# A change to a kernel

A Trainium2 kernel in Tile. Each change is traced through the code before it is run; then its result is given, and at the end why.

## The reference

~~~python
import jax, jax.numpy as jnp
from jax import lax
import numpy as np
D_MODEL = 1024
BATCH = 1
SEQ = 1024
DEPTH = 1
CHUNK = 64
EPS = 1e-6
N_BRANCH = 2
CONV_DIM = D_MODEL
CONV_WIDTH = 3
SSM_EXPAND = 2
D_SSM = SSM_EXPAND * D_MODEL
SSM_HEAD_DIM = 64
SSM_HEADS = D_SSM // SSM_HEAD_DIM
SSM_GROUPS = 8
SSM_STATE = 128
SSM_CONV_WIDTH = 4
SSM_CONV_DIM = D_SSM + 2 * SSM_GROUPS * SSM_STATE
DT_MIN = 1e-3
DT_MAX = 1e-1
D_FF = 4 * D_MODEL
N_MOD = 6
kernel_name = "hybrid_shortconv_ssd_gated_trunk"
def proj_sizes():
    return (N_BRANCH * D_MODEL,
            CONV_DIM, CONV_DIM, CONV_DIM,
            D_SSM,
            SSM_CONV_DIM,
            SSM_HEADS)
def rms_norm(x, w):
    xf = x.astype(jnp.float32)
    y = xf * lax.rsqrt(jnp.mean(xf * xf, axis=-1, keepdims=True) + EPS)
    return (y * w.astype(jnp.float32)).astype(x.dtype)
def causal_depthwise_conv(x, w):
    k = w.shape[0]
    return lax.conv_general_dilated(
        x, w[:, None, :].astype(x.dtype), window_strides=(1,), padding=((k - 1, 0),),
        dimension_numbers=('NWC', 'WIO', 'NWC'), feature_group_count=x.shape[-1])
def ssd_scan(x, a, b, c):
    bsz, seqlen, h, p = x.shape
    g, n = b.shape[-2:]
    r = h // g
    nc = seqlen // CHUNK
    def to_chunks(t):
        return jnp.moveaxis(t.reshape(bsz, nc, CHUNK, *t.shape[2:]), 1, 0)
    xs = (to_chunks(x.reshape(bsz, seqlen, g, r, p)),
          to_chunks(a.reshape(bsz, seqlen, g, r)),
          to_chunks(b), to_chunks(c))
    tril = jnp.tril(jnp.ones((CHUNK, CHUNK), dtype=bool))[None, :, :, None, None]
    def step(state, inp):
        xq, aq, bq, cq = inp
        a_cum = jnp.cumsum(aq, axis=1)
        seg = a_cum[:, :, None] - a_cum[:, None, :]
        decay = jnp.exp(jnp.where(tril, seg, -jnp.inf))
        scores = jnp.einsum('btgn,bsgn->btsg', cq, bq)
        y_diag = jnp.einsum('btsg,btsgr,bsgrp->btgrp', scores, decay, xq)
        y_off = jnp.einsum('btgn,bgrpn->btgrp', cq, state) * jnp.exp(a_cum)[..., None]
        to_end = jnp.exp(a_cum[:, -1:] - a_cum)
        new_state = (state * jnp.exp(a_cum[:, -1])[..., None, None]
                     + jnp.einsum('bsgn,bsgr,bsgrp->bgrpn', bq, to_end, xq))
        return new_state, y_diag + y_off
    state0 = jnp.zeros((bsz, g, r, p, n), jnp.float32)
    _, y = lax.scan(step, state0, xs)
    return jnp.moveaxis(y, 0, 1).reshape(bsz, seqlen, h, p)
def mixer_sublayer(u, w_in, conv_w, ssm_conv_w, ssm_conv_b, dt_bias, a_log, d_skip,
                   ssm_norm_w, w_conv_out, w_ssm_out, w_o):
    bsz, seqlen, _ = u.shape
    proj = u @ w_in
    split_at = [int(v) for v in np.cumsum(proj_sizes())[:-1]]
    gl, cb, cc, cx, z, xbc, dt = jnp.split(proj, split_at, axis=-1)
    y_conv = cb * causal_depthwise_conv(cc * cx, conv_w)
    p_conv = y_conv @ w_conv_out
    xbc = jax.nn.silu(causal_depthwise_conv(xbc, ssm_conv_w) + ssm_conv_b.astype(xbc.dtype))
    xbc = xbc.astype(jnp.float32)
    xs, bs, cs = jnp.split(xbc, [D_SSM, D_SSM + SSM_GROUPS * SSM_STATE], axis=-1)
    xs = xs.reshape(bsz, seqlen, SSM_HEADS, SSM_HEAD_DIM)
    bs = bs.reshape(bsz, seqlen, SSM_GROUPS, SSM_STATE)
    cs = cs.reshape(bsz, seqlen, SSM_GROUPS, SSM_STATE)
    dt = jax.nn.softplus(dt.astype(jnp.float32) + dt_bias.astype(jnp.float32))
    a = -jnp.exp(a_log.astype(jnp.float32))
    y = ssd_scan(xs * dt[..., None], dt * a, bs, cs)
    y = y + d_skip.astype(jnp.float32)[:, None] * xs
    y = y.reshape(bsz, seqlen, D_SSM) * jax.nn.silu(z.astype(jnp.float32))
    yg = y.reshape(bsz, seqlen, SSM_GROUPS, D_SSM // SSM_GROUPS)
    yg = yg * lax.rsqrt(jnp.mean(yg * yg, axis=-1, keepdims=True) + EPS)
    y = (yg.reshape(bsz, seqlen, D_SSM) * ssm_norm_w.astype(jnp.float32)).astype(u.dtype)
    p_ssm = y @ w_ssm_out
    g_conv, g_ssm = jnp.split(jax.nn.sigmoid(gl), 2, axis=-1)
    merged = g_conv * p_conv + g_ssm * p_ssm
    return merged @ w_o
def setup_inputs(seed: int = 0) -> dict:
    key = jax.random.key(seed)
    ks = jax.random.split(key, 24)
    d_proj = sum(proj_sizes())
    f32 = jnp.float32
    def nrm(k, shape, scale):
        return jax.random.normal(k, shape, f32) * scale
    dt0 = jnp.exp(jax.random.uniform(ks[10], (DEPTH, SSM_HEADS), f32,
                                     np.log(DT_MIN), np.log(DT_MAX)))
    dt_bias = dt0 + jnp.log(-jnp.expm1(-dt0))
    return {
        "x": nrm(ks[0], (BATCH, SEQ, D_MODEL), 1.0),
        "c": nrm(ks[1], (BATCH, D_MODEL), 1.0),
        "w_ada": nrm(ks[2], (DEPTH, D_MODEL, N_MOD * D_MODEL), 0.5 * D_MODEL ** -0.5),
        "b_ada": nrm(ks[3], (DEPTH, N_MOD * D_MODEL), 0.02),
        "ln1": 1.0 + nrm(ks[4], (DEPTH, D_MODEL), 0.1),
        "ln2": 1.0 + nrm(ks[5], (DEPTH, D_MODEL), 0.1),
        "w_in": nrm(ks[6], (DEPTH, D_MODEL, d_proj), D_MODEL ** -0.5),
        "conv_w": nrm(ks[7], (DEPTH, CONV_WIDTH, CONV_DIM), CONV_WIDTH ** -0.5),
        "ssm_conv_w": nrm(ks[8], (DEPTH, SSM_CONV_WIDTH, SSM_CONV_DIM), SSM_CONV_WIDTH ** -0.5),
        "ssm_conv_b": nrm(ks[9], (DEPTH, SSM_CONV_DIM), 0.01),
        "dt_bias": dt_bias,
        "a_log": jnp.log(jax.random.uniform(ks[11], (DEPTH, SSM_HEADS), f32, 1.0, 16.0)),
        "d_skip": 1.0 + nrm(ks[12], (DEPTH, SSM_HEADS), 0.1),
        "ssm_norm_w": 1.0 + nrm(ks[13], (DEPTH, D_SSM), 0.1),
        "w_conv_out": nrm(ks[14], (DEPTH, CONV_DIM, D_MODEL), CONV_DIM ** -0.5),
        "w_ssm_out": nrm(ks[15], (DEPTH, D_SSM, D_MODEL), D_SSM ** -0.5),
        "w_o": nrm(ks[16], (DEPTH, D_MODEL, D_MODEL), D_MODEL ** -0.5),
        "w_up": nrm(ks[17], (DEPTH, D_MODEL, D_FF), D_MODEL ** -0.5),
        "w_down": nrm(ks[18], (DEPTH, D_FF, D_MODEL), D_FF ** -0.5),
        "final_norm": 1.0 + nrm(ks[19], (D_MODEL,), 0.1),
    }
def reference(x, c, w_ada, b_ada, ln1, ln2, w_in, conv_w, ssm_conv_w, ssm_conv_b,
              dt_bias, a_log, d_skip, ssm_norm_w, w_conv_out, w_ssm_out, w_o,
              w_up, w_down, final_norm):
    bsz = x.shape[0]
    c_act = jax.nn.silu(c)
    for i in range(DEPTH):
        mod = (c_act @ w_ada[i] + b_ada[i]).reshape(bsz, N_MOD, D_MODEL)[:, :, None, :]
        shift1, scale1, gate1 = mod[:, 0], mod[:, 1], mod[:, 2]
        shift2, scale2, gate2 = mod[:, 3], mod[:, 4], mod[:, 5]
        u = rms_norm(x, ln1[i]) * (1.0 + scale1) + shift1
        mix = mixer_sublayer(u, w_in[i], conv_w[i], ssm_conv_w[i], ssm_conv_b[i], dt_bias[i],
                             a_log[i], d_skip[i], ssm_norm_w[i], w_conv_out[i],
                             w_ssm_out[i], w_o[i])
        x = x + gate1 * mix
        u2 = rms_norm(x, ln2[i]) * (1.0 + scale2) + shift2
        hid = jnp.square(jax.nn.relu(u2 @ w_up[i]))
        x = x + gate2 * (hid @ w_down[i])
    return rms_norm(x, final_norm)
_drawn_inputs = setup_inputs
def setup_inputs(seed=0):
    import zlib
    import numpy as np
    out = dict(_drawn_inputs(seed))
    spreads = {}
    factors = {'ssm_conv_b': 8.0, 'd_skip': 7.332, 'ssm_norm_w': 3.407}
    for name, (base, spread) in spreads.items():
        noise = np.random.default_rng([zlib.crc32(name.encode()), seed]).standard_normal(out[name].shape)
        drawn = base * np.exp(spread * noise) if base else spread * noise
        out[name] = __import__('jax').numpy.asarray(drawn.astype(out[name].dtype))
    for name, factor in factors.items():
        out[name] = (out[name] * factor).astype(out[name].dtype)
    return out
~~~

## The kernel

This version passes the check below. Parts that the changes do not touch are left out, as marked.

~~~python
import contextlib
import concourse.bass as bass
import concourse.tile as tile
from concourse import mybir
from concourse.masks import make_identity, make_upper_triangular
F32 = mybir.dt.float32
F32R = mybir.dt.float32r
I32 = mybir.dt.int32
AF = mybir.ActivationFunctionType
ALU = mybir.AluOpType
PSUM = bass.MemoryType.PSUM
DRAM = bass.MemoryType.DRAM
P = 128
T = 1024
H = 512
KT = 8
NH = 32
NG = 8
NC_ = 8
EPS = 1e-6
RSQRT_SEED = 0x5F3759DF
NYE = 4
PARTS = ((0, 512, (1, 4, 6)), (512, 256, (1, 3, 4, 6)), (768, 256, (2, 5)))
LN1, LN2, FNORM = 0, 8, 16
CONVW = 24
SCW = CONVW + 24
SCB = SCW + 128
SNW = SCB + 32
BADA = SNW + 16
DSK = BADA + 48
NPAR = DSK + 16
def hybrid_trunk(tc, xT, par, hrows, crow, wada1, wada2, win, wdt, wco, wso, wo, wup, wdn, out):
    nc = tc.nc
    pe, act, dve, pool, sp = nc.tensor, nc.scalar, nc.vector, nc.gpsimd, nc.sync
    def tt(o, a, b, op, eng=dve):
        return eng.tensor_tensor(out=o, in0=a, in1=b, op=op)
    def stt(o, a, s, b, op0, op1):
        return dve.scalar_tensor_tensor(out=o, in0=a, scalar=s, in1=b, op0=op0, op1=op1)
    def tsc(o, a, s1, s2, op0, op1, eng=dve):
        return eng.tensor_scalar(out=o, in0=a, scalar1=s1, scalar2=s2, op0=op0, op1=op1)
    hs = [slice(0, H), slice(H, T)]
    cp = tc.alloc_tile_pool(name="const", bufs=1)
    wp = tc.alloc_tile_pool(name="weights", bufs=4)
    dp = tc.alloc_tile_pool(name="scratch", bufs=1, space=DRAM)
    cp2 = tc.alloc_tile_pool(name="const2", bufs=1, side="right")
    mm = tc.alloc_tile_pool(name="mm", bufs=4, space=PSUM)
    prm = cp.tile([P, NPAR], F32, name="prm")
    ident = cp.tile([P, P], F32, name="ident")
    tri = cp.tile([P, P], F32, name="tri")
    ones = cp.tile([P, P], F32, name="ones")
    onec = cp.tile([P, P], F32R, name="onec")
    mcol = cp.tile([P, 48], F32, name="mcol")
    s1c = cp.tile([P, 8], F32, name="s1c")
    s2c = cp.tile([P, 8], F32, name="s2c")
    g1c = cp.tile([P, 8], F32, name="g1c")
    cp.tile([P, 24], F32, name="lpad")
    dcs = cp2.tile([P, 64], F32, name="dc")
    rp = tc.alloc_tile_pool(name="rpad", bufs=1, side="right")
    rp.tile([P, 24], F32, name="rpad")
    gl_d = dp.tile([16, P, T], F32, name="gl_d")
    y_d = dp.tile([16, P, T], F32, name="y_d")
    at_d = dp.tile([8, P, T], F32, name="at_d")
    s_d = dp.tile([8, P, T], F32, name="s_d")
    ac_d = dp.tile([NH, T], F32, name="ac_d")
    ssq_d = dp.tile([NG, T], F32, name="ssq_d")
    rst_d = dp.tile([NG, T], F32, name="rst_d")
    x1_d = dp.tile([8, P, T], F32, name="x1_d")
    hid_d = dp.tile([32, P, T], F32, name="hid_d")
    z_d = dp.tile([16, P, T], F32, name="z_d")
    yc_d = dp.tile([8, P, T], F32, name="yc_d")
    def load_raw(src):
        raw = wp.tile([P, T], F32, name="wraw", bufs=3)
        sp.dma_start(raw, src)
        return raw
    def load_w(src, raw=None, eng=dve):
        if raw is None:
            raw = load_raw(src)
        hi = wp.tile([P, T], F32R, name="whi")
        act.copy(hi, raw)
        lo = wp.tile([P, T], F32R, name="wlo")
        tt(lo, raw, hi.bitcast(F32), ALU.subtract, eng=eng)
        return hi, lo
    def split(hi, lo, src):
        act.copy(hi, src)
        tt(lo, src, hi.bitcast(F32), ALU.subtract)
    def shift_split(hi, lo, src, col):
        act.activation(hi, src, AF.Identity, bias=col)
        return stt(lo, src, col, hi.bitcast(F32), ALU.add, ALU.subtract)
    last_mm = [None]
    def mm3(outs, wh, wl, xh, xl, start, stop):
        for o, h_, l_ in zip(outs, xh, xl):
            pe.matmul(o, lhsT=wh, rhs=h_, start=start, stop=False)
            pe.matmul(o, lhsT=wh, rhs=l_, start=False, stop=False)
        for o, h_ in zip(outs, xh):
            last_mm[0] = pe.matmul(o, lhsT=wl, rhs=h_, start=False, stop=stop)
    def proj(w, xh, xl, nk=KT, base=0, halves=(0, 1), width=H):
        wh, wl = w
        ps = [mm.tile([P, H], F32, name="mm")[:, :width] for _ in halves]
        for k in range(nk):
            c0 = base + k * P
            mm3(ps, wh[:, c0:c0 + P], wl[:, c0:c0 + P], [xh[k][h] for h in halves], [xl[k][h] for h in halves],
                k == 0, k == nk - 1)
        return ps
    def gtile(g):
        return 40 + 6 * g
    def tops_of(x4, c2, dc):
        t11, t12, t21, t22 = x4
        tt(t11, t12, t11, ALU.subtract)
        stt(t12, t22, dc, t12, ALU.add, ALU.subtract)
        stt(t22, t22, c2, t11, ALU.add, ALU.subtract)
        stt(t21, t21, c2, t22, ALU.add, ALU.subtract)
        return t11, t22, t12, t21
    def strassen_pair(tp_, w0, w1, X, evac):
        a, b, c, d = [mm.tile([P, H], F32, name="mm") for _ in range(4)]
        r0, r1 = load_raw(w0), load_raw(w1)
        k1, k2 = hs
        def prod(o, w, i, x, first, last):
            for k in range(4):
                s_ = slice(i * H + k * P, i * H + k * P + P)
                for j, (l_, r_) in enumerate(((w[0], x[k][0]), (w[0], x[k][1]), (w[1], x[k][0]))):
                    last_mm[0] = pe.matmul(o, lhsT=l_[:, s_], rhs=r_, start=first and k == j == 0,
                                           stop=k == 3 and j == 2, skip_group_check=True)
        def wsplit(src, n=T):
            hi = wp.tile([P, T], F32R, name="whi")[:, :n]
            act.copy(hi, src)
            lo = wp.tile([P, T], F32R, name="wlo")[:, :n]
            tt(lo, src, hi.bitcast(F32), ALU.subtract)
            return hi, lo
        wa = wsplit(r0)
        s12 = tp_.tile([P, T], F32, name="s12", bufs=1)
        s34 = tp_.tile([P, T], F32, name="s34", bufs=1)
        tt(s12[:, k1], r1[:, k1], r1[:, k2], ALU.add)
        tt(s12[:, k2], s12[:, k1], r0[:, k1], ALU.subtract)
        w12 = wsplit(s12)
        tt(s34[:, k1], r0[:, k1], r1[:, k1], ALU.subtract)
        tt(s34[:, k2], r0[:, k2], s12[:, k2], ALU.subtract)
        w34 = wsplit(s34)
        wb = wsplit(r1[:, k2], H)
        cu, cq, cy = [tp_.tile([P, H], F32, name=n) for n in ("cu", "cq", "cy")]
        prod(a, wa, 0, X["11"], True, False)
        act.copy(cu, a)
        prod(b, w12, 1, X["T2"], True, True)
        tt(cu, b, cu, ALU.add)
        prod(c, w12, 0, X["T1"], True, False)
        tt(cq, c, cu, ALU.add)
        prod(d, w34, 0, X["T3"], True, False)
        tt(cq, d, cq, ALU.add)
        evac(1, 1, cq)
        prod(a, wa, 1, X["21"], False, True)
        evac(0, 0, a)
        prod(c, w34, 1, X["22"], False, True)
        tt(cy, c, cu, ALU.add)
        evac(0, 1, cy)
        prod(d, wb, 0, X["T4"], False, True)
        tt(cu, d, cu, ALU.add)
        evac(1, 0, cu)
    def rsqrt_eps(tp, src, scale, shape, tag):
        if shape[1] <= 8:
            n = shape[1]
            a = tp.tile([P, 32], F32, name=tag)
            m, r, t = a[:, 0:n], a[:, n:2 * n], a[:, 2 * n:3 * n]
        else:
            m, r, t = [tp.tile(shape, F32, name=tag + i) for i in "mrt"]
# ... lines 164 to 166 left out
        for _ in range(3):
            tt(t, r, r, ALU.mult)
            stt(t, t, -0.5, m, ALU.mult, ALU.mult)
            stt(r, t, 1.5, r, ALU.add, ALU.mult)
        return r
    class Stats:
        def __init__(self, tp, pp, eng, nsum, tag=0, width=H):
            self.tp, self.pp, self.eng, self.nsum, self.tag, self.w = tp, pp, eng, nsum, tag, width
            self.n = 0
        def cols(self, sq, first, last):
            if first:
                self.st = self.pp.tile([P, H], F32, name="st")
            for j in range(self.w // P):
                pe.matmul(self.st[:, j:j + 1], lhsT=sq[:, j * P:j * P + P], rhs=ones[:, 0:1],
                          start=first and j == 0, stop=last, skip_group_check=True)
        def add(self, src):
            n, self.n = self.n, self.n + 1
            acc = self.nsum and n == 0
            s_ = self.tp.tile([P, H], F32, name="sacc" if acc else f"ssq{self.tag}", bufs=2)[:, :self.w]
            act.activation(s_, src, AF.Square)
            if acc:
                self.acc = s_
            elif n < self.nsum:
                self.last_add = tt(self.acc, self.acc, s_, ALU.add, eng=self.eng)
                if n == self.nsum - 1:
                    self.cols(self.acc, True, n == 7)
            else:
                self.cols(s_, n == 0, n == 7)
            if n == 7:
                st = self.st
                nb = self.w // P
                r = rsqrt_eps(self.tp, st[:, 0:nb], 1.0 / T, [P, nb], "nst")
                dg = self.tp.tile([P, 4, P], F32, name="sdg", bufs=1)[:, 0:nb, :]
                self.dg = tt(dg, ident.unsqueeze(1).broadcast_to([P, nb, P]), r.unsqueeze(2).broadcast_to([P, nb, P]), ALU.mult)
                self.rb = self.pp.tile([P, H], F32, name="st")[:, :self.w]
                pe.matmul(self.rb, lhsT=ones, rhs=dg.rearrange("p j t -> p (j t)"), start=True, stop=True)
    d0 = tc.alloc_tile_pool(name="dtc", bufs=1, side="right")
    dt_t = d0.tile([P, NC_, NH], F32, name="dt_t")
    de_t = d0.tile([P, NC_, NH], F32, name="de_t")
    acum = d0.tile([P, NC_, NH], F32, name="acum")
    edec = d0.tile([P, NC_, NH], F32, name="edec")
    hw = d0.tile([P, 128], F32, name="hw")
    hb = d0.tile([P, 64], F32, name="hb")[:, 0:32]
    z2 = d0.tile([P, NC_ * NH], F32, name="z2")
    up = tc.alloc_tile_pool(name="u", bufs=1, side="right")
    uh = [[up.tile([P, H], F32R, name=f"uh{k}{h}") for h in (0, 1)] for k in range(KT)]
    ul = [[up.tile([P, H], F32R, name=f"ul{k}{h}") for h in (0, 1)] for k in range(KT)]
    cbp = tc.alloc_tile_pool(name="cbp", bufs=1)
    glp = tc.alloc_tile_pool(name="glp", bufs=2)
    xk = {k: tc.alloc_tile_pool(name=f"xk{k}", bufs=1) for k in (3, 2, 1, 0)}
    p0x = tc.alloc_tile_pool(name="p0x", bufs=1)
    p0 = tc.alloc_tile_pool(name="p0", bufs=2)
    ps0 = tc.alloc_tile_pool(name="ps0", bufs=2, space=PSUM)
    cb = cbp.tile([P, T], F32, name="cb")
    ct = glp.tile([P, T], F32, name="ct", tag="glt")
# ... lines 222 to 224 left out
    make_upper_triangular(nc, tri, val=1.0, diag=True)
    crw = glp.tile([1, T], F32, name="crw", tag="glt")
    sp.dma_start(crw, crow)
    sp.dma_start(prm, par)
    for h in (0, 1):
        ps = mm.tile([P, H], F32, name="mm")
        pe.matmul(ps, lhsT=ones[0:1, :], rhs=crw[:, hs[h]], start=True, stop=True)
        act.activation(ct[:, hs[h]], ps, AF.Tanh, scale=0.5)
        stt(cb[:, hs[h]], ct[:, hs[h]], 1.0, ps, ALU.add, ALU.mult)
    xt = [[xk[k % 4].tile([P, H], F32, name=f"x{k}{h}") for h in (0, 1)] for k in range(KT)]
    wa = {}
    def load_ada(j):
        for q in (1, 0):
            wa[j, q] = p0.tile([P, T], F32, name="wada", bufs=8)
            sp.dma_start(wa[j, q], wada1[j, :, q])
# ... lines 240 to 247 left out
    raws.append(p0.tile([P, T], F32, name='wx', bufs=1))
    sp.dma_start(raws[3], win[3])
    wps = mm.tile([P, H], F32, name="mm")
    def gemv(w_, o):
        return dve.tensor_tensor_reduce(out=w_, in0=w_, in1=cb, scale=0.5, scalar=prm[:, BADA + o:BADA + o + 1],
                                        op0=ALU.mult, op1=ALU.add, accum_out=mcol[:, o:o + 1])
    def warm(n, x_):
        for _ in range(n):
            pe.matmul(wps, lhsT=ones, rhs=x_, start=True, stop=True)
    warm(4, xt[0][0])
    st = ps0.tile([P, H], F32, name="st")
    for h in (0, 1):
        acc = None
        for k in range(KT):
            sq = p0.tile([P, H], F32, name="ssq" if k else "sacc", bufs=4 if k else 2)
# ... lines 263 to 273 left out
    for h in (0, 1):
        dg = p0.tile([P, 4, P], F32, name="sdg", bufs=1)
        rdy = tt(dg, ident.unsqueeze(1).broadcast_to([P, 4, P]),
                 r[:, 4 * h:4 * h + 4].unsqueeze(2).broadcast_to([P, 4, P]), ALU.mult)
        ps = ps0.tile([P, H], F32, name="st")
        pe.matmul(ps, lhsT=ones, rhs=dg.rearrange("p j t -> p (j t)"), start=True, stop=True)
        rb = p0x.tile([P, H], F32, name=f"rb{h}")
        rbc = act.copy(rb, ps)
        rbs.append(rb)
    ws = []
    sps = [[None, None] for _ in range(4)]
    for h in (0, 1):
        for f in range(4):
            pl, nm = (mm, "mm") if f < 2 else (ps0, ("sx", "st")[h])
            sps[f][h] = pl.tile([P, H], F32, name=nm)
# ... lines 289 to 310 left out
    def gl_evac(f, ps):
        t = glp.tile([P, T], F32, name="glt")
        for h in (0, 1):
            act.activation(t[:, hs[h]], ps[h], AF.Tanh, scale=0.5)
        act.dma_start(gl_d[f], t)
# ... lines 316 to 319 left out
    ws = [load_w(win[f]) for f in (4, 5)]
    tks, X = [], {n: [] for n in ("11", "21", "22", "T1", "T2", "T3", "T4")}
    dc1 = dcs[:, 8:12]
    tt(dc1, mcol[:, 4:8], mcol[:, 0:4], ALU.subtract)
    for k in range(4):
        tks.append(tc.alloc_tile_pool(name=f"tk{k}", bufs=1, side="right", reuse_waits="tile"))
        with tc.issue_after(rdy.ins):
            ts4 = tops_of(xt[k] + xt[k + 4], mcol[:, 4 + k:5 + k], dc1[:, k:k + 1])
        for i, t in enumerate(ts4):
            o = [tks[-1].tile([P, H], F32R, name=f"t{i}{j}") for j in (0, 1)]
# ... lines 330 to 337 left out
    p0d = tc.alloc_tile_pool(name="p0d", bufs=1, reuse_waits="tile")
    wdr = p0d.tile([P, KT, NH], F32, name="wdr")
    sp.dma_start(wdr, wdt)
    wd = p0d.tile([P, KT, 2 * NH], F32R, name="wd")
    act.copy(wd[:, :, 0:NH], wdr)
    tt(wd[:, :, NH:2 * NH], wdr, wd[:, :, 0:NH].bitcast(F32), ALU.subtract)
    dtT = p0d.tile([2 * NH, T], F32, name="dtT", tag="dact")
    for h in (0, 1):
        ps = ps0.tile([P, H], F32, name="st")
# ... lines 347 to 350 left out
    sel = p0d.tile([2 * NH, NH], F32, name="sel")
    tt(sel, ident[:2 * NH, 0:NH], ident[:2 * NH, NH:2 * NH], ALU.add)
    ps = ps0.tile([P, H], F32, name="st")
# ... lines 354 to 359 left out
    pe1 = tc.alloc_tile_pool(name="pe1", bufs=2, reuse_waits="tile")
    gem = iter(range(32))
    def gemvs(n):
        for _, i in zip(range(n), gem):
            w_ = pe1.tile([P, T + 32], F32, name="wv", bufs=1)[:, 0:T]
            pool.dma_start(w_, wada2[i])
            gemv(w_, 16 + i)
    def as3(a):
        return a.rearrange("p (c h) -> p c h", c=NC_)
    def dt_chain():
        dc_ = pe1.tile([P, T + 32], F32, name="wv", bufs=1)
# ... lines 371 to 392 left out
    for f in range(6, 16, 2):
        ts_ = [glp.tile([P, T], F32, name="glt") for _ in (0, 1)]
        def gl_ev(i, h, src):
            act.activation(ts_[i][:, hs[h]], src, AF.Tanh, scale=0.5)
# ... lines 397 to 403 left out
    for g in range(NG):
        ts_ = [glp.tile([P, T], F32, name="glt") for _ in (0, 1)]
        def z_ev(i, h, src):
            t = ts_[i][:, hs[h]]
            act.activation(t, src, AF.Tanh, scale=0.5)
            stt(t, t, 1.0, src, ALU.add, ALU.mult)
# ... lines 410 to 415 left out
    def taps(o, v, f):
        w0 = CONVW + 3 * f
        act.mul(o, v[:, 2:2 + T], prm[:, w0 + 2:w0 + 3])
        for j in (1, 0):
            stt(o, v[:, j:j + T], prm[:, w0 + j:w0 + j + 1], o, ALU.mult, ALU.add)
    for f0 in range(0, NYE, 2):
        ys_ = []
        for f in (f0, f0 + 1):
            y = glp.tile([P, T], F32, name="glt")
            v = pe1.tile([P, T + 32], F32, name="wv", bufs=1)
            pool.memset(v[:, 0:2], 0.0)
            keep = {}
            def v_ev(i, h, src):
                if (i, h) == (1, 1):
                    keep[0] = src
                elif (i, h) == (0, 0):
                    act.copy(y[:, hs[0]], src)
                else:
                    tt(v[:, 2 + H * h:2 + H * h + H], src, keep[0] if h else y[:, hs[0]], ALU.mult)
# ... lines 435 to 437 left out
        def y_ev(i, h, src):
            tt(ys_[i][:, hs[h]], src, ys_[i][:, hs[h]], ALU.mult)
# ... lines 440 to 443 left out
    for p_ in reversed(tks):
        p_.release()
    p0e = tc.alloc_tile_pool(name="p0e", bufs=1, reuse_waits="tile")
    ps1 = tc.alloc_tile_pool(name="ps1", bufs=2, space=PSUM)
    with tc.issue_after(last_mm[0].ins):
        strict = p0e.tile([P, P], F32, name="strict")
        tsc(strict, tri, -1.0, 1.0, ALU.mult, ALU.add)
        ps = ps1.tile([P, H], F32, name="st")
        pe.matmul(ps[:, :C2], lhsT=tri, rhs=z2, start=True, stop=True)
        act.copy(acum.rearrange("p c h -> p (c h)"), ps[:, :C2])
        ps = ps1.tile([P, H], F32, name="st")
        pe.matmul(ps[:, :C2], lhsT=strict, rhs=z2, start=True, stop=True)
        pe.matmul(ps[:, C2:2 * C2], lhsT=ones, rhs=z2, start=True, stop=True)
        v = p0e.tile([P, C2], F32, name="v")
# ... lines 458 to 460 left out
        acT = p0e.tile([NH, T], F32, name="acT", tag="dact")
        for h in (0, 1):
            ps = ps1.tile([P, H], F32, name="st")
# ... lines 464 to 471 left out
    p2g = [tc.alloc_tile_pool(name=f"p2g{i}", bufs=1, reuse_waits="tile") for i in (0, 1)]
    p2 = tc.alloc_tile_pool(name="p2", bufs=2, reuse_waits="tile")
    p2t = tc.alloc_tile_pool(name="p2t", bufs=2, reuse_waits="tile")
    pcf = tc.alloc_tile_pool(name="pcf", bufs=2, reuse_waits="tile")
    psA = tc.alloc_tile_pool(name="psA", bufs=2, space=PSUM)
    psB = tc.alloc_tile_pool(name="psB", bufs=1, space=PSUM)
    psC = tc.alloc_tile_pool(name="psC", bufs=1, space=PSUM)
    def xbc_tile(win_i, ci, dst):
        ps = proj(load_w(win[win_i]), uh, ul)
        raw = p2t.tile([P, T + 3], F32, name="raw")
# ... lines 482 to 484 left out
        a = p2t.tile([P, T], F32, name="cacc")
# ... lines 486 to 491 left out
    def proj_group(g):
        pg = p2g[g % 2]
        xs = pg.tile([P, 2, T], F32, name="xs")
        bf = pg.tile([P, T], F32, name="bf")
        cf = pg.tile([P, T], F32, name="cf")
        b = gtile(g)
        xbc_tile(b + 0, 2 * g, xs[:, 0, :])
        xbc_tile(b + 1, 2 * g + 1, xs[:, 1, :])
        xbc_tile(b + 2, 16 + g, bf)
        xbc_tile(b + 3, 24 + g, cf)
        return xs, bf, cf
    def ssd_group(g, xs, bf, cf, prev):
        state = None
        for c in range(NC_):
            cs = slice(c * P, c * P + P)
            acb = p2.tile([P, 4, P], F32, name="acb")
            sp.dma_start(acb, ac_d[4 * g:4 * g + 4, cs].partition_broadcast(P))
            A = psA.tile([P, 512], F32, name="A")
# ... lines 510 to 513 left out
            smk = p2.tile([P, P], F32, name="smk")
            tt(smk, A[:, 0:P], tri, ALU.mult)
            xd = p2.tile([P, 4, 64], F32, name="xd")
            xq = A[:, 128:384].rearrange("p (r k) -> p r k", r=4)
            tt(xd, xq, dt_t[:, c, 4 * g:4 * g + 4].unsqueeze(2).broadcast_to([P, 4, 64]), ALU.mult)
            if c < NC_ - 1:
                bt = p2.tile([P, P], F32, name="bt")
                act.copy(bt, A[:, 384:512])
                xe = p2.tile([P, 4, 64], F32, name="xe")
                tt(xe, xq, de_t[:, c, 4 * g:4 * g + 4].unsqueeze(2).broadcast_to([P, 4, 64]), ALU.mult)
            seg = p2.tile([P, 4, P], F32, name="seg")
# ... lines 525 to 529 left out
            Bk = psB.tile([P, 512], F32, name="B")
# ... lines 531 to 535 left out
            if c > 0:
# ... lines 537 to 540 left out
                ebc = p2.tile([P, 2, P], F32, name="ebc")
                for q in (0, 1):
                    act.activation(ebc[64 * q:64 * q + 64], acb[64 * q:64 * q + 64, q::2, :], AF.Exp)
                t1 = p2.tile([P, 2, P], F32, name="t1")
# ... lines 545 to 552 left out
            if c < NC_ - 1:
                C = psC.tile([P, H], F32, name="C")[:, 0:256]
                last = pe.matmul(C, lhsT=bt, rhs=xe.rearrange("p r k -> p (r k)"), start=True, stop=True)
                ns = p2.tile([P, 4, 64], F32, name="state")
# ... lines 557 to 565 left out
            if c == 5:
                zs = [p2.tile([P, T], F32, name="zs") for _ in (0, 1)]
# ... lines 568 to 576 left out
    def finish(prev, last):
# ... lines 578 to 581 left out
        for h in (0, 1):
            sqh, sql = [p2.tile([P, H], F32R, name=n, bufs=1) for n in ("sqh", "sql")]
            split(sqh, sql, zs[0][:, hs[h]])
            row = p2.tile([1, H], F32, name="row", bufs=1)
            ps = psC.tile([P, H], F32, name="C")
# ... lines 587 to 591 left out
    def rstd(i):
        sq = p2.tile([32, P], F32, name="sq", bufs=1)
        sp.dma_start(sq, ssq_d[4 * i:4 * i + 4].rearrange("g (c t) -> (g c) t", t=P))
        r = rsqrt_eps(p2, sq, 1.0 / 1024.0, [32, P], "y")
        tsc(r, r, 0.5, None, ALU.mult, ALU.bypass)
        act.dma_start(rst_d[4 * i:4 * i + 4].rearrange("g (c t) -> (g c) t", t=P), r)
    def conv_tile(f):
        ccs = pcf.tile([P, T], F32, name="ccs")
        v = pcf.tile([P, T + 2], F32, name="vv")
# ... lines 601 to 612 left out
    def drive(gen):
        try:
            next(gen)
            return None
        except StopIteration as e:
            return e.value
# ... lines 619 to 629 left out
    yy = tc.alloc_tile_pool(name="yy", bufs=8, side="right", reuse_waits="tile")
    yc = []
    for f in range(8):
        ccs = pcf.tile([P, T], F32, name="ccs")
        sp.dma_start(ccs, yc_d[f])
        y = yy.tile([P, 2, T], F32R, name="ys")
# ... lines 636 to 640 left out
    gp = tc.alloc_tile_pool(name="gp", bufs=3, side="right", reuse_waits="tile")
    gen = ssd_group(NG - 1, *cur, prev)
    prev = None
    for f in range(8):
        drive(gen)
        gt = gp.tile([P, T], F32, name="gt")
        sp.dma_start(gt, gl_d[f])
        ps = proj(load_w(wco[f]), ych, ycl)
# ... lines 649 to 652 left out
    p4 = tc.alloc_tile_pool(name="p4", bufs=2, side="right", reuse_waits="tile")
    mh = [[None, None] for _ in range(8)]
    ml = [[None, None] for _ in range(8)]
    at = [[None, None] for _ in range(8)]
    for b in range(4):
        yh, yl = [], []
        for k in range(4):
            kk = 4 * b + k
            if k % 2 == 0:
                rb_ = p4.tile([P, T], F32, name="rb", bufs=1)
                sp.dma_start(rb_, rst_d[kk // 2].partition_broadcast(P))
            yr = p4.tile([P, T], F32, name="yr")
            sp.dma_start(yr, y_d[kk])
            stt(yr, yr, prm[:, SNW + kk:SNW + kk + 1], rb_, ALU.mult, ALU.mult)
            ys = yy.tile([P, 2, T], F32R, name="ys")
# ... lines 668 to 670 left out
        if b == 1:
            for p_ in (psC, psB, psA, p2, p2g[1], p2g[0]):
                p_.release()
            sl = tc.alloc_tile_pool(name="slots", bufs=17, reuse_waits="tile")
            p5 = tc.alloc_tile_pool(name="p5", bufs=2, side="right", reuse_waits="tile")
        for f in range(8):
            if f % 2 == 0:
                w = load_w(wso[b, f // 2])
            if b == 0:
# ... lines 680 to 683 left out
                gt = gp.tile([P, T], F32, name="gt")
# ... lines 685 to 689 left out
            if b > 1:
                gt = gp.tile([P, T], F32, name="gt")
                sp.dma_start(gt, gl_d[8 + f])
            if b == 2:
                pc = p5.tile([P, T], F32, name="pc")
                sp.dma_start(pc, at_d[f])
            ps = proj(w, yh, yl, nk=4, base=(f % 2) * 512)
            for h in (0, 1):
                if b == 1:
                    at[f][h] = sl.tile([P, H], F32, name=f"s{h}")
# ... lines 700 to 706 left out
                if b == 3:
# ... lines 708 to 710 left out
                    mh[f][h] = sl.tile([P, H], F32R, name=f"s{h}")
                    ml[f][h] = sl.tile([P, H], F32R, name=f"s{h}")
# ... lines 713 to 718 left out
    xp = tc.alloc_tile_pool(name="x1", bufs=1, side="right", reuse_waits="tile")
    p6 = tc.alloc_tile_pool(name="p6", bufs=2, side="right", reuse_waits="tile")
    tp = tc.alloc_tile_pool(name="tops", bufs=1, reuse_waits="tile")
    pst = tc.alloc_tile_pool(name="pst", bufs=2, space=PSUM)
    x1 = [[None, None] for _ in range(8)]
    u2 = [[None, None] for _ in range(8)]
    for h in (0, 1):
        st = Stats(p6, pst, pool, 7)
        for f in range(8):
            x_ = xp.tile([P, H], F32, name=f"x{f}{h}")
            sp.dma_start(x_, xT[f, :, hs[h]])
            ps, = proj(load_w(wo[f]), mh, ml, halves=(h,))
            stt(x_, ps, g1c[:, f:f + 1], x_, ALU.mult, ALU.add)
            x1[f][h] = x_
            st.add(x_)
            act.dma_start(x1_d[f, :, hs[h]], x_)
        for k in range(8):
            x_ = x1[k][h]
            stt(x_, x_, s2c[:, k:k + 1], st.rb, ALU.mult, ALU.mult)
            u2[k][h] = [sl.tile([P, H], F32R, name=f"s{h}") for _ in (0, 1)]
            shift_split(*u2[k][h], x_, mcol[:, 24 + k:25 + k])
    u2h, u2l = [[[u2[k][h][i] for h in (0, 1)] for k in range(8)] for i in (0, 1)]
    ws = [load_w(wup[i]) for i in range(4)]
    for h in (0, 1):
        for i in range(4):
            ps, = proj(ws[i], u2h, u2l, halves=(h,))
            r = p6.tile([P, H], F32, name="hid0", bufs=3)
            act.activation(r, ps, AF.Relu)
            act.activation(r, r, AF.Square)
            pool.dma_start(hid_d[i, :, hs[h]], r)
    X = {n: [] for n in ("11", "21", "22", "T1", "T2", "T3", "T4")}
    tt(dcs[:, 0:4], mcol[:, 28:32], mcol[:, 24:28], ALU.subtract)
    for k in range(4):
        for i, t in enumerate(tops_of(x1[k] + x1[k + 4], mcol[:, 28 + k:29 + k], dcs[:, k:k + 1])):
            o = [(sl.tile([P, H], F32R, name="s1") if i == 3 else tp.tile([P, H], F32R, name=f"t{i}{k}{j}")) for j in (0, 1)]
            split(*o, t)
            X[f"T{i + 1}"].append(o)
        X["11"].append(u2[k][0])
        X["21"].append(u2[k + 4][0])
        X["22"].append(u2[k + 4][1])
    p6.release()
    xp.release()
    ph = tc.alloc_tile_pool(name="hids", bufs=2, side="right", reuse_waits="tile")
    pe_ = tc.alloc_tile_pool(name="up", bufs=2, side="right", reuse_waits="tile")
    def load_hid(i):
        hr = ph.tile([P, T], F32, name="hr")
        pool.dma_start(hr, hid_d[i])
        return hr
    for f in range(4, 32, 2):
        hid = [pe_.tile([P, T], F32, name="hid", bufs=3) for _ in (0, 1)]
        def up_evac(i, h, src):
            r = hid[i][:, hs[h]]
            act.activation(r, src, AF.Relu)
            act.activation(r, r, AF.Square)
        strassen_pair(pe_, wup[f], wup[f + 1], X, up_evac)
        for i in (0, 1):
            st_ = pool.dma_start(hid_d[f + i], hid[i])
        if f == 24:
            with tc.issue_after(st_.ins):
                hrs = [load_hid(i) for i in range(2)]
    pe_.release()
    tp.release()
    sl.release()
    p7 = tc.alloc_tile_pool(name="p7", bufs=2, reuse_waits="tile")
    xp = tc.alloc_tile_pool(name="x2", bufs=1, reuse_waits="tile")
    x1 = [[xp.tile([P, H], F32, name=f"y{f}{h}") for h in (0, 1)] for f in range(8)]
    for b in range(8):
        hid = []
        for i in range(4):
            hr = hrs.pop(0) if hrs else load_hid(4 * b + i)
            if i < 2 and b % 2 == 0:
                t = ph.tile([P, 2, T], F32R, name="hida")
            else:
                t = p7.tile([P, 2, T], F32R, name="hid", bufs=6)
            split(t[:, 0, :], t[:, 1, :], hr)
            hid.append(t)
        hh = [[t[:, 0, hs[0]], t[:, 0, hs[1]]] for t in hid]
        hl = [[t[:, 1, hs[0]], t[:, 1, hs[1]]] for t in hid]
        if b < 7:
            for f in range(8):
                if f % 2 == 0:
                    w = load_w(wdn[b, f // 2])
                if b == 0:
                    for h in (0, 1):
                        sp.dma_start(x1[f][h], x1_d[f, :, hs[h]])
                ps = proj(w, hh, hl, nk=4, base=(f % 2) * 512)
                for h in (0, 1):
                    stt(x1[f][h], ps[h], mcol[:, 40 + f:41 + f], x1[f][h], ALU.mult, ALU.add)
        else:
            ws = [load_w(wdn[b, i]) for i in range(4)]
            for t0, tw, onpool in PARTS:
                h, o = t0 // H, t0 % H
                win_ = slice(o, o + tw)
                st = Stats(p7, pst, pool, 6, width=tw)
                xs_ = [x1[f][h][:, win_] for f in range(8)]
                for f in range(8):
                    ps, = proj(ws[f // 2], [[v[h][:, win_]] for v in hh], [[v[h][:, win_]] for v in hl],
                               nk=4, base=(f % 2) * 512, halves=(0,), width=tw)
                    stt(xs_[f], ps, mcol[:, 40 + f:41 + f], xs_[f], ALU.mult, ALU.add)
                    st.add(xs_[f])
                    if f in onpool:
                        act.mul(xs_[f], xs_[f], prm[:, FNORM + f:FNORM + f + 1])
                rbs_ = p7.tile([P, H], F32, name="ut")[:, :tw]
                act.copy(rbs_, st.rb)
                for f in range(8):
                    if f in onpool:
                        tt(xs_[f], xs_[f], rbs_, ALU.mult, eng=pool)
                    else:
                        stt(xs_[f], xs_[f], prm[:, FNORM + f:FNORM + f + 1], st.rb, ALU.mult, ALU.mult)
                    (sp if f % 2 else act).dma_start(out[f, :, t0:t0 + tw], xs_[f])
    for p_ in (pst, xp, p7, ph, rp, cp2, mm, dp, wp, cp):
        p_.release()
def kernel(**inputs):
    import numpy as np
    import concourse.bacc as bacc
    from concourse.bass_utils import run_bass_kernel_spmd
    a = {k: np.asarray(v) for k, v in inputs.items()}
    D = 1024
    def cols(v):
        v = np.asarray(v)
        return v.reshape(-1, P).T
    def tiles(w, kt=KT):
        k, f = w.shape
        return np.ascontiguousarray(w.reshape(k // P, P, f // P, P).transpose(2, 1, 0, 3)).reshape(f // P, P, k)
    def kblocks(w):
        k, f = w.shape
        r = w.reshape(k // 512, 4, P, f // 256, 2, P)
        return np.ascontiguousarray(r.transpose(0, 3, 2, 4, 1, 5)).reshape(k // 512, f // 256, P, 1024)
    x = a["x"][0]
    wada = a["w_ada"][0]
    bada = a["b_ada"][0]
    w_in = a["w_in"][0]
    par = np.concatenate([
        cols(a["ln1"][0]), cols(a["ln2"][0]), cols(a["final_norm"]),
        a["conv_w"][0].reshape(3, 8, P).transpose(2, 1, 0).reshape(P, 24),
# ... lines 854 to 858 left out
    for f in range(8):
        for base in (3072, 4096, 2048):
            order.append(w_in[:, base + 128 * f:base + 128 * f + 128])
    for g in range(8):
        order.append(w_in[:, 7168 + 256 * g:7168 + 256 * g + 256])
        order.append(w_in[:, 9216 + 128 * g:9216 + 128 * g + 128])
        order.append(w_in[:, 10240 + 128 * g:10240 + 128 * g + 128])
        order.append(w_in[:, 5120 + 256 * g:5120 + 256 * g + 256])
    adaT = wada.T.reshape(6, 8, P, D)
    arrays = {
        "xT": x.T.reshape(8, P, T),
        "par": par,
        "hrows": np.stack([a["dt_bias"][0], a["a_log"][0]]),
        "crow": a["c"],
        "wada1": adaT[0:2].transpose(1, 2, 0, 3),
        "wada2": adaT[2:].reshape(32, P, D),
        "win": tiles(np.concatenate(order, axis=1)),
        "wdt": w_in[:, 11264:].reshape(8, P, 32).transpose(1, 0, 2),
        "wco": tiles(a["w_conv_out"][0]),
        "wso": kblocks(a["w_ssm_out"][0]),
        "wo": tiles(a["w_o"][0]),
        "wup": tiles(a["w_up"][0]),
        "wdn": kblocks(a["w_down"][0]),
    }
    arrays = {f"in_{k}": np.ascontiguousarray(v) for k, v in arrays.items()}
    nc = bacc.Bacc("TRN2", target_bir_lowering=False, num_devices=1, dynamic_dma_scratch_size=4096)
    aps = [nc.dram_tensor(k, v.shape, mybir.dt.from_np(v.dtype), kind="ExternalInput").ap() for k, v in arrays.items()]
    out = nc.dram_tensor("out_T", (8, P, T), F32, kind="ExternalOutput").ap()
    with tile.TileContext(nc, schedule_with_timeline_sim=True) as tc:
        hybrid_trunk(tc, *aps, out)
    r = run_bass_kernel_spmd(nc, [arrays], core_ids=[0])
    o = r.results[0]["out_T"]
    return np.ascontiguousarray(o.reshape(D, T).T).reshape(1, T, D)
~~~

## The check

Each version is built for the chip and then run in the instruction-level simulator with its race detector on. The run must end, and the outputs must be finite and agree with the reference within bounds. A version can fail by a data race, a semaphore race, a deadlock, NaN or inf, wrong values, a read of memory that it has not written, or a refusal by the build. The simulator fills memory that was never written with NaN and refuses most reads of bytes that still belong to an earlier tile. Tile gives a tile its slot at its first write; tiles of one tag take their slots in the order in which the code first writes them, while other ready work may be reordered; a deadlock over slots is found when the kernel is built. The race detector takes semaphore waits and drains, with what follows from them, as order. Queue order serves between TensorE's matmuls and transposes, except in the row-tile case below; on another engine it does not order a compute instruction's write after an earlier compute instruction's read, whatever the distance. It also counts as data races, when nothing orders them, two engines on one PSUM bank and 32-partition quadrant, reads included; two matmuls from different row tiles of one tiling mode into one bank and quadrant; and two Pool instructions in which different Q7 cores both read or both write the same 16 partitions, the cores being counted from each operand's start partition. A wait on an engine's compute instruction covers its earlier compute instructions. Most reads of SBUF or PSUM bytes last written under another tensor's name are refused, padding included.

## Change 1, to the kernel above

~~~diff
--- before.py
+++ after.py
@@ -29,7 +29,7 @@
 BADA = SNW + 16
 DSK = BADA + 48
 NPAR = DSK + 16
-def hybrid_trunk(tc, xT, par, hrows, crow, wada1, wada2, win, wdt, wco, wso, wo, wup, wdn, out):
+def hybrid_trunk(tc, xT, par, hrows, crow, wada1, wada2, win, wdt, wco, wso, wo, wup, wdt_, wdn, out):
     nc = tc.nc
     pe, act, dve, pool, sp = nc.tensor, nc.scalar, nc.vector, nc.gpsimd, nc.sync
     def tt(o, a, b, op, eng=dve):
@@ -65,7 +65,8 @@
     ssq_d = dp.tile([NG, T], F32, name="ssq_d")
     rst_d = dp.tile([NG, T], F32, name="rst_d")
     x1_d = dp.tile([8, P, T], F32, name="x1_d")
-    hid_d = dp.tile([32, P, T], F32, name="hid_d")
+    hid_d = dp.tile([8, P, T], F32, name="hid_d")
+    op_d = dp.tile([3, 4, P, 7, H], F32, name="op_d")
     z_d = dp.tile([16, P, T], F32, name="z_d")
     yc_d = dp.tile([8, P, T], F32, name="yc_d")
     def load_raw(src):
@@ -110,7 +111,7 @@
         stt(t22, t22, c2, t11, ALU.add, ALU.subtract)
         stt(t21, t21, c2, t22, ALU.add, ALU.subtract)
         return t11, t22, t12, t21
-    def strassen_pair(tp_, w0, w1, X, evac):
+    def strassen_pair(tp_, w0, w1, X, evac, keep=True):
         a, b, c, d = [mm.tile([P, H], F32, name="mm") for _ in range(4)]
         r0, r1 = load_raw(w0), load_raw(w1)
         k1, k2 = hs
@@ -136,7 +137,7 @@
         tt(s34[:, k2], r0[:, k2], s12[:, k2], ALU.subtract)
         w34 = wsplit(s34)
         wb = wsplit(r1[:, k2], H)
-        cu, cq, cy = [tp_.tile([P, H], F32, name=n) for n in ("cu", "cq", "cy")]
+        cu, cq = [tp_.tile([P, H], F32, name=n) for n in ("cu", "cq")]
         prod(a, wa, 0, X["11"], True, False)
         act.copy(cu, a)
         prod(b, w12, 1, X["T2"], True, True)
@@ -149,6 +150,7 @@
         prod(a, wa, 1, X["21"], False, True)
         evac(0, 0, a)
         prod(c, w34, 1, X["22"], False, True)
+        cy = tp_.tile([P, H], F32, name="cy") if keep else cq
         tt(cy, c, cu, ALU.add)
         evac(0, 1, cy)
         prod(d, wb, 0, X["T4"], False, True)
@@ -738,7 +740,7 @@
             u2[k][h] = [sl.tile([P, H], F32R, name=f"s{h}") for _ in (0, 1)]
             shift_split(*u2[k][h], x_, mcol[:, 24 + k:25 + k])
     u2h, u2l = [[[u2[k][h][i] for h in (0, 1)] for k in range(8)] for i in (0, 1)]
-    ws = [load_w(wup[i]) for i in range(4)]
+    ws = [load_w(wup[24 + i]) for i in range(4)]
     for h in (0, 1):
         for i in range(4):
             ps, = proj(ws[i], u2h, u2l, halves=(h,))
@@ -758,75 +760,155 @@
         X["22"].append(u2[k + 4][1])
     p6.release()
     xp.release()
-    ph = tc.alloc_tile_pool(name="hids", bufs=2, side="right", reuse_waits="tile")
+    ph = tc.alloc_tile_pool(name="hids", bufs=3, side="right", reuse_waits="tile")
     pe_ = tc.alloc_tile_pool(name="up", bufs=2, side="right", reuse_waits="tile")
-    def load_hid(i):
-        hr = ph.tile([P, T], F32, name="hr")
-        pool.dma_start(hr, hid_d[i])
+    def stage(src):
+        hr = ph.tile([P, 2, H], F32, name="hr")
+        pool.dma_start(hr, src)
         return hr
-    for f in range(4, 32, 2):
-        hid = [pe_.tile([P, T], F32, name="hid", bufs=3) for _ in (0, 1)]
+    def stage_hid(i):
+        return stage(hid_d[i].rearrange("p (h t) -> p h t", h=2))
+    ups = [(8 * s + k, 8 * s + k + 4, s, k) for s in range(3) for k in range(4)] + [(28, 29, 3, 4), (30, 31, 3, 6)]
+    for i0, i1, s, k in ups:
+        hp = pe_.tile([P, 7, H], F32, name="hp")
         def up_evac(i, h, src):
-            r = hid[i][:, hs[h]]
+            r = hp[:, 2 * i + h, :]
             act.activation(r, src, AF.Relu)
             act.activation(r, r, AF.Square)
-        strassen_pair(pe_, wup[f], wup[f + 1], X, up_evac)
-        for i in (0, 1):
-            st_ = pool.dma_start(hid_d[f + i], hid[i])
-        if f == 24:
+        strassen_pair(pe_, wup[i0], wup[i1], X, up_evac, keep=False)
+        if s == 3:
+            for i in (0, 1):
+                pool.dma_start(hid_d[k + i], hp[:, 2 * i:2 * i + 2, :].rearrange("p h t -> p (h t)"))
+            continue
+        x11, x12, x21, x22, t1, t2, t4 = [hp[:, i, :] for i in range(7)]
+        tt(t1, x12, x11, ALU.subtract)
+        tt(x12, x22, x12, ALU.subtract)
+        tt(t2, x22, t1, ALU.subtract)
+        tt(t4, x21, t2, ALU.subtract)
+        st_ = pool.dma_start(op_d[s, k], hp)
+        if (s, k) == (2, 2):
             with tc.issue_after(st_.ins):
-                hrs = [load_hid(i) for i in range(2)]
+                hrs = [stage_hid(i) for i in range(2)]
     pe_.release()
     tp.release()
     sl.release()
-    p7 = tc.alloc_tile_pool(name="p7", bufs=2, reuse_waits="tile")
+    op = tc.alloc_tile_pool(name="ops", bufs=5, reuse_waits="tile")
     xp = tc.alloc_tile_pool(name="x2", bufs=1, reuse_waits="tile")
+    ds = tc.alloc_tile_pool(name="ds", bufs=4, side="right", reuse_waits="tile")
     x1 = [[xp.tile([P, H], F32, name=f"y{f}{h}") for h in (0, 1)] for f in range(8)]
-    for b in range(8):
-        hid = []
-        for i in range(4):
-            hr = hrs.pop(0) if hrs else load_hid(4 * b + i)
-            if i < 2 and b % 2 == 0:
-                t = ph.tile([P, 2, T], F32R, name="hida")
+    cus = [xp.tile([P, H], F32, name=f"c{p}") for p in range(4)]
+    def operand(srcs):
+        t = op.tile([P, 2, 4, H], F32R, name="op")
+        for q, s_ in enumerate(srcs):
+            split(t[:, 0, 2 * q:2 * q + 2, :], t[:, 1, 2 * q:2 * q + 2, :], s_())
+        return t
+    def hid_block(b):
+        hh, hl = [], []
+        for j in (0, 1):
+            t = operand([lambda i=4 * b + 2 * j + q: hrs.pop(0) if hrs else stage_hid(i) for q in (0, 1)])
+            for q in (0, 1):
+                hh.append([t[:, 0, 2 * q + h, :] for h in (0, 1)])
+                hl.append([t[:, 1, 2 * q + h, :] for h in (0, 1)])
+        return hh, hl
+    def gate(f, h, src):
+        stt(x1[f][h], src, mcol[:, 40 + f:41 + f], x1[f][h], ALU.mult, ALU.add)
+    hh, hl = hid_block(0)
+    for f in range(8):
+        if f % 2 == 0:
+            w = load_w(wdn[0, f // 2])
+        for h in (0, 1):
+            sp.dma_start(x1[f][h], x1_d[f, :, hs[h]])
+        ps = proj(w, hh, hl, nk=4, base=(f % 2) * 512)
+        for h in (0, 1):
+            gate(f, h, ps[h])
+    def raw_of(s, parts):
+        r = ds.tile([P, 2, H], F32, name="dr")
+        for i, (f, k) in enumerate(parts):
+            sp.dma_start(r[:, i, :], wdt_[s, f, :, hs[k]])
+        return [r[:, i, :] for i in range(len(parts))]
+    for s in range(3):
+        bank, s12 = [None] * 4, [None] * 4
+        def piece(n, p):
+            f0, f1 = 2 * p, 2 * p + 1
+            if n < 2:
+                return raw_of(s, [(f0, n)])[0], wdt_[s, f0, :, hs[n]]
+            if n == 6:
+                return raw_of(s, [(f1, 1)])[0], wdt_[s, f1, :, hs[1]]
+            if n == 2:
+                a21, a22 = raw_of(s, [(f1, 0), (f1, 1)])
+                a11, = raw_of(s, [(f0, 0)])
+                s12[p] = ds.tile([P, 2, H], F32, name="s12")
+                tt(s12[p][:, 0, :], a21, a22, ALU.add)
+                tt(s12[p][:, 1, :], s12[p][:, 0, :], a11, ALU.subtract)
+                return s12[p][:, 1, :], None
+            if n == 3:
+                return s12[p][:, 0, :], None
+            v = ds.tile([P, H], F32, name="s34", bufs=3)
+            if n == 4:
+                a12, = raw_of(s, [(f0, 1)])
+                tt(v, a12, s12[p][:, 1, :], ALU.subtract)
             else:
-                t = p7.tile([P, 2, T], F32R, name="hid", bufs=6)
-            split(t[:, 0, :], t[:, 1, :], hr)
-            hid.append(t)
-        hh = [[t[:, 0, hs[0]], t[:, 0, hs[1]]] for t in hid]
-        hl = [[t[:, 1, hs[0]], t[:, 1, hs[1]]] for t in hid]
-        if b < 7:
-            for f in range(8):
-                if f % 2 == 0:
-                    w = load_w(wdn[b, f // 2])
-                if b == 0:
-                    for h in (0, 1):
-                        sp.dma_start(x1[f][h], x1_d[f, :, hs[h]])
-                ps = proj(w, hh, hl, nk=4, base=(f % 2) * 512)
-                for h in (0, 1):
-                    stt(x1[f][h], ps[h], mcol[:, 40 + f:41 + f], x1[f][h], ALU.mult, ALU.add)
-        else:
-            ws = [load_w(wdn[b, i]) for i in range(4)]
-            for t0, tw, onpool in PARTS:
-                h, o = t0 // H, t0 % H
-                win_ = slice(o, o + tw)
-                st = Stats(p7, pst, pool, 6, width=tw)
-                xs_ = [x1[f][h][:, win_] for f in range(8)]
-                for f in range(8):
-                    ps, = proj(ws[f // 2], [[v[h][:, win_]] for v in hh], [[v[h][:, win_]] for v in hl],
-                               nk=4, base=(f % 2) * 512, halves=(0,), width=tw)
-                    stt(xs_[f], ps, mcol[:, 40 + f:41 + f], xs_[f], ALU.mult, ALU.add)
-                    st.add(xs_[f])
-                    if f in onpool:
-                        act.mul(xs_[f], xs_[f], prm[:, FNORM + f:FNORM + f + 1])
-                rbs_ = p7.tile([P, H], F32, name="ut")[:, :tw]
-                act.copy(rbs_, st.rb)
-                for f in range(8):
-                    if f in onpool:
-                        tt(xs_[f], xs_[f], rbs_, ALU.mult, eng=pool)
+                a11, a21 = raw_of(s, [(f0, 0), (f1, 0)])
+                tt(v, a11, a21, ALU.subtract)
+            return v, None
+        for n, blk in enumerate((0, 2, 5, 4, 3, 1, 6)):
+            t = operand([lambda q=q: stage(op_d[s, 2 * q:2 * q + 2, :, blk, :].rearrange("k p t -> p k t")) for q in (0, 1)])
+            first = n in (0, 2, 3, 5)
+            for q in (0, 1):
+                wh = wp.tile([P, T], F32R, name="whi")
+                wl = wp.tile([P, T], F32R, name="wlo")
+                for i in (0, 1):
+                    val, src = piece(n, 2 * q + i)
+                    act.copy(wh[:, hs[i]], val)
+                    if src is None:
+                        tt(wl[:, hs[i]], val, wh[:, hs[i]].bitcast(F32), ALU.subtract)
                     else:
-                        stt(xs_[f], xs_[f], prm[:, FNORM + f:FNORM + f + 1], st.rb, ALU.mult, ALU.mult)
-                    (sp if f % 2 else act).dma_start(out[f, :, t0:t0 + tw], xs_[f])
-    for p_ in (pst, xp, p7, ph, rp, cp2, mm, dp, wp, cp):
+                        act.mul(wl[:, hs[i]], val, -1.0)
+                        pool.dma_start(wl[:, hs[i]], src, accum_op=ALU.add)
+                for i in (0, 1):
+                    p = 2 * q + i
+                    if first:
+                        bank[p] = mm.tile([P, H], F32, name="mm")
+                    o = bank[p]
+                    for k in range(4):
+                        c_ = slice(i * H + k * P, i * H + k * P + P)
+                        for j, (l_, r_) in enumerate(((wh, 0), (wh, 1), (wl, 0))):
+                            pe.matmul(o, lhsT=l_[:, c_], rhs=t[:, r_, k, :], start=first and k == j == 0,
+                                      stop=k == 3 and j == 2, skip_group_check=True)
+                    if n == 0 and s == 0:
+                        act.copy(cus[p], o)
+                    elif n in (0, 2):
+                        tt(cus[p], o, cus[p], ALU.add)
+                    else:
+                        gate(2 * p + (n in (3, 5, 6)), int(n in (3, 4, 5)), o)
+    for p in range(4):
+        for f, h in ((2 * p, 1), (2 * p + 1, 1), (2 * p + 1, 0)):
+            gate(f, h, cus[p])
+    ds.release()
+    p7 = tc.alloc_tile_pool(name="p7", bufs=2, side="right", reuse_waits="tile")
+    hh, hl = hid_block(1)
+    ws = [load_w(wdn[1, i]) for i in range(4)]
+    for t0, tw, onpool in PARTS:
+        h, o = t0 // H, t0 % H
+        win_ = slice(o, o + tw)
+        st = Stats(p7, pst, pool, 6, width=tw)
+        xs_ = [x1[f][h][:, win_] for f in range(8)]
+        for f in range(8):
+            ps, = proj(ws[f // 2], [[v[h][:, win_]] for v in hh], [[v[h][:, win_]] for v in hl],
+                       nk=4, base=(f % 2) * 512, halves=(0,), width=tw)
+            stt(xs_[f], ps, mcol[:, 40 + f:41 + f], xs_[f], ALU.mult, ALU.add)
+            st.add(xs_[f])
+            if f in onpool:
+                act.mul(xs_[f], xs_[f], prm[:, FNORM + f:FNORM + f + 1])
+        rbs_ = p7.tile([P, H], F32, name="ut")[:, :tw]
+        act.copy(rbs_, st.rb)
+        for f in range(8):
+            if f in onpool:
+                tt(xs_[f], xs_[f], rbs_, ALU.mult, eng=pool)
+            else:
+                stt(xs_[f], xs_[f], prm[:, FNORM + f:FNORM + f + 1], st.rb, ALU.mult, ALU.mult)
+            (sp if f % 2 else act).dma_start(out[f, :, t0:t0 + tw], xs_[f])
+    for p_ in (pst, xp, op, p7, ph, rp, cp2, mm, dp, wp, cp):
         p_.release()
 def kernel(**inputs):
     import numpy as np
@@ -878,7 +960,8 @@
         "wso": kblocks(a["w_ssm_out"][0]),
         "wo": tiles(a["w_o"][0]),
         "wup": tiles(a["w_up"][0]),
-        "wdn": kblocks(a["w_down"][0]),
+        "wdt_": np.stack([tiles(a["w_down"][0][1024 * i:1024 * i + 1024]) for i in range(3)]),
+        "wdn": kblocks(a["w_down"][0][3072:]),
     }
     arrays = {f"in_{k}": np.ascontiguousarray(v) for k, v in arrays.items()}
     nc = bacc.Bacc("TRN2", target_bir_lowering=False, num_devices=1, dynamic_dma_scratch_size=4096)
~~~

### Trace

1. Hunks in order.
   - The signature gains `wdt_`.
   - `hid_d` shrinks to 8 tiles, and `op_d` [3,4,P,7,H] is new.
   - `strassen_pair` gains `keep`; with it False, `cy` is `cq`.
   - The direct up tiles become `wup[24 + i]`.
   - `ph` has 3 bufs. `stage` and `stage_hid` are new, and `ups` fills `hp` [P,7,H] and stores it.
   - New pools are `op` and `ds`, and `x2` gains `cus`.
   - The down projection becomes block 0, three seven-product rounds and block 1 as the tail.
   - The host gains `wdt_` and cuts `wdn` to rows 3072 on.

2. Arguments and host layout. The dict order is `wup`, `wdt_`, `wdn`, and the signature has the same order. `tiles` of a 1024-row slice gives [8,P,1024], so `wdt_` is [3,8,P,1024]. Columns `hs[0]` hold K tiles 0..3 and `hs[1]` hold 4..7. `kblocks` of the last 1024 rows gives [2,4,P,1024]; `wdn[0]` and `wdn[1]` are the only indices used.

3. Hidden tile mapping. The direct loop computes hidden 24..27 and stores them at `hid_d[0..3]`. `ups` starts (0,4,0,0), passes (10,14,1,2), and ends (28,29,3,4), (30,31,3,6). The last two store to `hid_d[4..7]`. `hid_block(0)` reads 0..3 against rows 3072..3583, and `hid_block(1)` reads 4..7 against 3584..4095. Triples s=0..2 cover 0..23, with tile k in the upper K half and k+4 in the lower. Every tile is covered once.

4. Does reusing `cq` as `cy` lose data? `evac(1, 1, cq)` reads it on ScalarE into `hp` index 3. `tt(cy, c, cu, ALU.add)` overwrites it later, and Tile orders that write after the read. `v_ev`, which keeps `src` in `keep[0]`, needs `cq` to survive, but that call uses the default `keep=True`. The local dict `keep` in the caller is another scope. Both uses hold.

5. Contents of `hp`. Index 2*i+h gives x11, x12, x21, x22 at 0..3. Then T1 = x12-x11 at 4, index 1 becomes T3 = x22-x12, T2 = x22-T1 at 5 and T4 = x21-T2 at 6. T1 is computed before x12 is overwritten. All seven planes are written before `pool.dma_start(op_d[s, k], hp)`. For s=3 only planes 0..3 are written and only those are stored, so no unwritten byte is read.

6. Products, against `strassen_pair`.
   - n=0 takes block 0 with A11. n=1 takes block 2 (x21) with A12 in the same bank; the sum is C11 and goes to `gate(2p,0)`.
   - n=2 takes T2 with S2 = A21+A22-A11 and goes to `cus`.
   - n=3 takes T1 with S1 and goes to `gate(2p+1,1)`.
   - n=4 adds x22 with S4 = A12-S2 and goes to `gate(2p,1)`.
   - n=5 takes T3 with S3 = A11-A21 and goes to `gate(2p+1,1)`.
   - n=6 adds T4 with A22 and goes to `gate(2p+1,0)`.
   - `cus` also holds A11·x11, is copied at s=0 and added at s=1,2, and finally goes to (2p,1), (2p+1,1), (2p+1,0).

   C12 = cu+M5+M3, C22 = cu+M5+M7 and C21 = cu+M7+A22·T4 match the old formulas. At n=1 the gate takes the accumulated bank, and n=0 added A11·x11 to `cus` separately, so nothing is counted twice.

7. PSUM. `bank[p]` is taken at n=0,2,3,5 from four `mm` slots. Could the resumed group at n=1, 4 or 6 overwrite? The starting matmul covers all 512 columns and 128 partitions. The Trainium skill's page on PSUM says bits stay set until the next `first_mm` there, and that reads by other engines do not change them. Nothing else allocates `mm` within a round, so the resumed matmul adds. For n=2 `bank[0]` needs the slot last read by the n=1 gate, which precedes it: no cycle. Tile serializes the read against the next write of that bank.

8. The low part of direct weights. `act.mul(wl[:, hs[i]], val, -1.0)` takes the unsplit weight; is `lo` then raw minus raw? The output is F32R, so it is rounded just as `wh` was, giving -hi. The DMA adds the raw DRAM slice, leaving raw-hi. The slices match: `hs[n]` of f0 for n=0,1, and `hs[1]` of f1 for n=6. Are accumulate and an f32 to f32r transfer legal? The Trainium skill's page on DMA ties both accumulate and cast to the GpSimd queue, which is the queue used. It does not say whether the two combine in one transfer, so some build risk stays. The page also warns about another access beside an accumulate: Tile waits for `act.mul` before it, and the matmuls wait for its completion. Halves i=0 and i=1 are disjoint bytes. The destination names each element once.

9. Slots. `op` holds one tile per n with 5 bufs, and two in each `hid_block`. `s12` has 4 tiles live from n=2 to n=4, with 4 bufs, reused only in the next s. At n=2, `dr` takes two short-lived tiles out of 4. `s34` has 3 and dies after its split. `hr` has 3: two prefetched, then popped in order by `hid_block(0)` before tiles 2 and 3 are staged. `whi` and `wlo` use two each per n out of 4. No later write is needed to free an earlier slot.

10. Space in the up phase, per partition. `hp` 28672, `s12` and `s34` 8192, `cu` and `cq` 8192 make 45056; `ph` is 12288; together 57344. The old pair was 24576+32768, also 57344. The peak is unchanged.

11. Space in the down phase. `op` 81920, `x2` 40960, `ds` 16384+16384+6144 = 38912, `ph` 12288, `wp` 45056, const 3584, const2 and rpad 352: total 223056 or so. Against it, the passing up phase has slots 69632, tops 49152, 57344, 45056 and 3936, which is 225120. The new phase is smaller and fits below 225280 (224 KiB less 4096). `p7` comes after `ds.release()` and is smaller than it. Release order is a stack on each side: `xp`, `op` left, and `p7`, `ph`, `rp`, `cp2` right.

12. Shapes and closures. `op_d[s, 2q:2q+2, :, blk, :]` as "k p t -> p k t" is [P,2,H], matching `hr`; q is bound by default, and the lambdas run inside `operand` before `blk` changes. `wh[:, c_]` is a 128-column slice of half i, and the moving operand is [P,512]. Each `gate` has one PSUM input. In the tail, `v[h][:, win_]` indexes [P,H] planes as before. `x1` is loaded from `x1_d` before its first gate.

13. Weighing. Algebra, indices, slots and bytes all agree. The riskiest new access is `pool.dma_start(wl[:, hs[i]], src, accum_op=ALU.add)`, closed in value by the F32R rounding in `act.mul(wl[:, hs[i]], val, -1.0)` and in order by Tile's wait on that instruction. The remaining doubt is whether the build takes an accumulating transfer into F32R. The forecast is a pass.

Verdict before the run: it passes the check (chance of passing: 80 in 100).

### Result

The version passed the check. It also gave the right result on a Trainium2 chip.

## Why change 1 passed

A near version gave wrong values:

~~~text
output 0 (1, 1024, 1024): relative error 1.827e-01 (under 2e-2 is asked for); farthest at (0, 571, 18): -3.336303949356079 for -0.1044735386967659
~~~

From that version to this one:

~~~diff
--- before.py
+++ after.py
@@ -112,5 +112,5 @@
         stt(t21, t21, c2, t22, ALU.add, ALU.subtract)
         return t11, t22, t12, t21
-    def strassen_pair(tp_, w0, w1, X, evac):
+    def strassen_pair(tp_, w0, w1, X, evac, keep=True):
         a, b, c, d = [mm.tile([P, H], F32, name="mm") for _ in range(4)]
         r0, r1 = load_raw(w0), load_raw(w1)
@@ -151,6 +151,7 @@
         evac(0, 0, a)
         prod(c, w34, 1, X["22"], False, True)
-        tt(cq, c, cu, ALU.add)
-        evac(0, 1, cq)
+        cy = tp_.tile([P, H], F32, name="cy") if keep else cq
+        tt(cy, c, cu, ALU.add)
+        evac(0, 1, cy)
         prod(d, wb, 0, X["T4"], False, True)
         tt(cu, d, cu, ALU.add)
@@ -775,5 +776,5 @@
             act.activation(r, src, AF.Relu)
             act.activation(r, r, AF.Square)
-        strassen_pair(pe_, wup[i0], wup[i1], X, up_evac)
+        strassen_pair(pe_, wup[i0], wup[i1], X, up_evac, keep=False)
         if s == 3:
             for i in (0, 1):
~~~

The place that could most easily break is the buffer behind `cy` in `strassen_pair`. The rule comes from the code: `v_ev` stores only a reference, `keep[0] = src`, when it receives `evac(1, 1, cq)`. It reads that reference at `evac(0, 1, cy)`, through `tt(v[...], src, keep[0] if h else ..., ALU.mult)`. `cq` must therefore outlive the write of the (0, 1) result.

The near version wrote `tt(cq, c, cu, ALU.add)` for every caller. `src` and `keep[0]` were then the same tile, so the second half of `v` held that product squared instead of `cc * cx`. Tile ordered every access, so nothing raced, and the values were finite but wrong. The message fits: 1.827e-01, farthest at row 571, which lies in the second half (512 to 1023). The message names no instruction; the three differing hunks do.

`cy = tp_.tile([P, H], F32, name="cy") if keep else cq` restores the separate tile for `v_ev`. The up phase passes `keep=False`, and `up_evac` reads `src` at once with `act.activation(r, src, AF.Relu)`, so sharing is sound there. A separate `cy` there would add 4096 bytes per partition to 225120, past the 225280 the trace allows (not run).

The trace in hindsight. The forecast was right. Step 4 decided it: it names `keep[0]` and the default `keep=True`, exactly what the near version lacked.

Step 11 is false in "total 223056 or so". The listed parts sum to 223072, still under 225280.

Step 12 is false in "Each `gate` has one PSUM input". The closing `gate(f, h, cus[p])` reads SBUF only; the others have one, so no instruction has two.

The up-phase sum of 225120 and the seven products recount correctly. Step 8 left open whether an accumulating transfer into F32R is accepted. The simulator pass settles that for the build, and the correct chip run settles it for the hardware. The call that passes `v_ev` to `strassen_pair` lies in left-out lines. Step 4 still holds there, because `keep` is a new parameter and the diff does not touch that call, so it takes the default.

To carry over. When a change lets two results of a shared helper use one buffer, check every caller's callback for one that stores the buffer's reference and reads it at a later callback, not only the callers being edited.
